# Convolution module with GLU, layer norms and a mixture-of-experts feed-forward layer

A Trainium2 kernel in raw Bass, and a series of changes to it. Each change is traced through the code, then its result is given.

The kernel multiplies the input by `w1` in high and low parts on PE, gates it on ACT and DVE, and runs a 31-tap depthwise convolution whose work is spread over DVE, ACT and Pool. It then normalises over channels, applies Silu, multiplies by `w2` into PSUM banks primed with bias and, for the second half of the tokens, scaled residual, normalises again and routes tokens to experts in quads. Weight chunks pass through `ring_r`: a raw slot, a high part copied by ACT and a low part subtracted by Pool or DVE. `running(j)` alternates the convolution sums between PSUM banks 7 and 6, while the rows of `terms` hold partial products and statistics. All order between engines comes from explicit semaphores, such as `w_hi`, `w_lo`, `w_used`, `taps`, `sums` and `var_in`.

## The inputs

The reference program's inputs, by name, type and shape:

~~~text
x: float32 [1, 256, 2048]
meta_tokens: float32 [16, 2048]
ln_mix_g: float32 [1, 2048]
ln_mix_b: float32 [1, 2048]
ln_ffn_g: float32 [1, 2048]
ln_ffn_b: float32 [1, 2048]
conv_pw1_w: float32 [1, 2048, 4096]
conv_pw1_b: float32 [1, 4096]
conv_dw_w: float32 [1, 31, 2048]
conv_dw_b: float32 [1, 2048]
conv_ln_g: float32 [1, 2048]
conv_ln_b: float32 [1, 2048]
conv_pw2_w: float32 [1, 2048, 2048]
conv_pw2_b: float32 [1, 2048]
mla_wdq: float32 [0, 2048, 512]
mla_q_norm_g: float32 [0, 512]
mla_wuq: float32 [0, 512, 3072]
mla_wdkv: float32 [0, 2048, 320]
mla_kv_norm_g: float32 [0, 256]
mla_wukv: float32 [0, 256, 4096]
mla_wo: float32 [0, 2048, 2048]
hgrn_w_in: float32 [0, 2048, 8192]
hgrn_lb_logits: float32 [1, 2048]
hgrn_norm_g: float32 [0, 128]
hgrn_wo: float32 [0, 2048, 2048]
router_w: float32 [2048, 32]
router_b: float32 [32]
moe_w_gate: float32 [1, 32, 2048, 512]
moe_w_up: float32 [1, 32, 2048, 512]
moe_w_down: float32 [1, 32, 512, 2048]
~~~

## The kernel

This version passes the check below. Parts that the changes do not touch are left out, as marked.

~~~python
import concourse.bass as bass
from concourse import mybir
from concourse.bass import ds
from contextlib import ExitStack
D = 2048
SEQ = 256
META = 16
LEN = META + SEQ
TAPS = 31
E = 32
GROUPS = 4
PER = E // GROUPS
FF = 512
P = 128
KT = D // P
TT = SEQ // P
SLOTS = 64
BLOCKS = SEQ // SLOTS
ALPHA = 2.0 ** 0.25
LN_EPS = 1e-5
PAD = TAPS - 1 - META
PAR = 5 + TAPS
RING = 12
RAW = 4
PARTS = 4
W1_CHUNKS = 2 * KT
W_CHUNKS = W1_CHUNKS + KT
QUAD = 4
QUADS = E // QUAD
PW2_LEAD = 2
MID_QUAD = 4
N_CONSTS = 9
BEGUN = 2
SUMMED = 4
DVE_TAPS = TAPS - BEGUN - SUMMED
WARM = 30
AFTER_LOGITS = 24
TERMS = 17
PAIR_OF = (0, 1, 2, 1)
TILE_OPS = DVE_TAPS + 3
SHIFT_TILES = 4
SHIFTED = ((0, 4),)
SQUARED = ((4, 8), (8, 12), (12, 14), (14, 15), (0, 4), (15, 16))
NORMED = ((0, 1), (1, 2), (2, 4), (4, 8), (8, 12), (12, 16))
def build(nc, xT_in, x_in, par_in, w1, w2, b2, ln1_g, ln1_b, ln2_g, ln2_b, rw_in, rb_in, wg, wu, wd, out):
    f32, bf16, u32, i32 = mybir.dt.float32, mybir.dt.bfloat16, mybir.dt.uint32, mybir.dt.int32
    f32r = mybir.dt.float32r
    ALU, ACT, AX = mybir.AluOpType, mybir.ActivationFunctionType, mybir.AxisListType
    ctx = ExitStack()
    with ctx:
        def sb(name, shape, dt=f32):
            return ctx.enter_context(nc.sbuf_tensor(name, shape, dt))
        def sem(name):
            return ctx.enter_context(nc.semaphore(name))
        def under(name, shape):
            with nc.sbuf_tensor(name, shape, f32r) as tensor:
                return tensor
        with nc.sbuf_tensor("ring_r", [P, RING, 2048], f32r) as ring_r, \
                nc.sbuf_tensor("xT_r", [P, KT, LEN], f32r) as xT_r:
# ... lines 60 to 68 left out
        conv = sb("conv", [P, KT, SEQ])
        x_hi = under("x_hi", [P, KT, LEN])
        h = sb("h", [P, TT, D])
        gain_bias_r = under("gain_bias_r", [P, 2, D])
        b2_rows = gain_bias_r[0:2, 1, :]
        ln_parts = gain_bias_r[:, 0, 0:4 * KT].rearrange("p (w a k) -> p w a k", w=2, a=2)
        h_lo_all = sb("h_lo_all", [P, 2, D])
        gain, bias = (conv[:, 8 * a:8 * a + 8, :].rearrange("p k t -> p (k t)") for a in range(2))
        gain_cols, bias_cols = sb("gain_cols", [P, KT]), sb("bias_cols", [P, KT])
        gain_k, bias_k = sb("gain_k", [P, KT]), sb("bias_k", [P, KT])
        row_sums = sb("row_sums", [P, 2, E])
        offset = sb("offset", [P, TT, E])
        par = sb("par", [P, KT * PAR])
        glu_sig = sb("glu_sig", [P, 2, LEN])
        u = sb("u", [P, 2, PAD + LEN])
        terms_r = under("terms_r", [P, TERMS, SEQ])
        terms = sb("terms", [P, TERMS, SEQ])
        mean_sb, rstd_c, var_c, newton = (terms[:, m, :] for m in range(TERMS - 4, TERMS))
        total_c, shift = terms[:, TERMS - 6, :], terms[:, TERMS - 5, :]
        minus_half = sb("minus_half", [P, TT])
        ones = sb("ones", [P, P])
        mean_w = sb("mean_w", [P, P])
        ident = sb("ident", [P, P])
        ident_alpha = sb("ident_alpha", [P, P])
        b2_cols = sb("b2_cols", [P, KT])
        b2_parts = sb("b2_parts", [P, 2, KT], f32r)
        ones_r = sb("ones_r", [64, P], f32r)
        before = sb("before", [P, P], bf16)
        ones_b = sb("ones_b", [P, P], bf16)
        rw = sb("rw", [P, KT * E])
        logit_parts = glu_sig[:, 0, 0:SEQ]
        norm_tmp = glu_sig[:, 1, 0:TT]
        rb = sb("rb", [P, E])
        stats = sb("stats", [P, TT, 4, 6])
        mv = sb("mv", [P, TT, 2])
        rstd = sb("rstd", [P, TT])
        score = sb("score", [P, TT, E])
# ... lines 106 to 130 left out
        def by_k(t, g):
            return h[:, t, g * 1024:(g + 1) * 1024].rearrange("p (n c) -> p c n", c=8)
# ... lines 133 to 141 left out
        ps = ctx.enter_context(nc.psum_tensor("ps", [P, 8, 512], f32))
        def running(j):
            bank = 7 - j % 2
            return ps[:, bank, 0:SEQ], ps[:, bank, SEQ:2 * SEQ]
        def products_of(j):
            return terms[:, SUMMED * (j % 2):SUMMED * (j % 2) + SUMMED, :]
# ... lines 148 to 159 left out
        SCALED_BANK = (6, 7, 3, 4)
        ROWS_BANK = (6, 2)
        ROWS_AT = (0, 32)
# ... lines 163 to 175 left out
        w_lo, w_lo_dve = sem("w_lo"), sem("w_lo_dve")
        w_used = sem("w_used")
        primed = sem("primed")
        s_hi_s, s_lo_s = sem("s_hi_s"), sem("s_lo_s")
        glu_s = sem("glu_s")
        made = sem("made")
        begun = sem("begun")
        taps = sem("taps")
        pool_terms = sem("pool_terms")
        pooled = sem("pooled")
        sums = sem("sums")
        kept = sem("kept")
        ones_r_s = sem("ones_r_s")
        b2_hi, b2_lo, b2_rows_s = sem("b2_hi"), sem("b2_lo"), sem("b2_rows_in")
        shift_ps, shifted = sem("shift_ps"), sem("shifted")
        centred = sem("centred")
        squared = sem("squared")
        var_in = sem("var_in")
        root = sem("root")
        var_ready = sem("var_ready")
        root_made = sem("root_made")
        pool_steps = sem("pool_steps")
        scaled = sem("scaled")
        silu_c = sem("silu_c")
        pw2 = sem("pw2")
        step = sem("step")
        cols_s = sem("cols_in")
        scaled_rw = sem("scaled_rw")
        rows_sum_in, sums_ps, sums_sb = sem("rows_sum_in"), sem("sums_ps"), sem("sums_sb")
        raw_0, raw_1 = sem("raw_0"), sem("raw_1")
        rows_ps = sem("rows_ps")
        ln_hi, ln_lo, ln_rows_s = sem("ln_hi"), sem("ln_lo"), sem("ln_rows_in")
        normed = sem("normed")
        hT_ps = sem("hT_ps")
        hT_sb = sem("hT_sb")
        h_hi_s, h_lo_s = sem("h_hi"), sem("h_lo")
        logits_T = sem("logits_T")
# ... lines 213 to 241 left out
        def wait(eng, s, value):
            if isinstance(value, int) and value <= 0:
                return
            eng.wait_ge(s, value)
        w1_v = w1.rearrange("(p k) n -> p k n", k=KT)
        DVE_LOWS = (1,)
        def low_made(eng, n):
            if isinstance(n, int) and n <= max(DVE_LOWS):
                if n in DVE_LOWS:
                    eng.wait_ge(w_lo_dve, DVE_LOWS.index(n) + 1)
                else:
                    eng.wait_ge(w_lo, n + 1 - sum(m < n for m in DVE_LOWS))
            else:
                eng.wait_ge(w_lo, n + 1 - len(DVE_LOWS))
        def raw_slot(n):
            return n % RAW
        def hi_slot(n):
            return RAW + 2 * (n % PARTS)
        def lo_slot(n):
            return RAW + 2 * (n % PARTS) + 1
# ... lines 262 to 264 left out
        LOADS = [("gate", 0, 0), ("up", 0, 2), ("gate", 1, 4), ("up", 1, 6), ("down", 0, 8), ("down", 1, 10)]
        def landed_before(s):
            return W_CHUNKS // RAW if s < RAW else 0
        def chunk_used(eng, s, items):
            if not (isinstance(items, int) and items <= 0):
                eng.wait_ge(freed[s], items)
        def last_use(kind, s):
            return s // 4 * 4 + 3 if kind != "down" else s + 1
        def in_halves(n):
            return isinstance(n, int) and n == 1
        def normed_in(k):
            return [a <= k < b for a, b in NORMED].index(True)
        def in_advance(n):
            return isinstance(n, int) and n == 2
        def n_is_first(n):
            return isinstance(n, int) and n == 0
        UP_END, DOWN_END = 7, 11
        def expert_of(m):
            return m % E
        def block_of(m):
            return m // E
        def load_quads(eng):
            eng.wait_ge(pairs_s, 1)
            return eng.value_load(quads_i[0:1, 0:1], min_val=QUADS, max_val=BLOCKS * QUADS)
        def load_last(eng):
            return eng.value_load(quads_i[0:1, 1:2], min_val=QUADS - 1, max_val=BLOCKS * QUADS - 1)
        def load_late(eng):
            return eng.value_load(quads_i[0:1, 3:4], min_val=MID_QUAD, max_val=(BLOCKS - 1) * QUADS + MID_QUAD)
        def load_late_adds(eng):
            return eng.value_load(quads_i[0:1, 4:5], min_val=16 * MID_QUAD - 8,
                                  max_val=16 * ((BLOCKS - 1) * QUADS + MID_QUAD) - 8)
        def load_last_adds(eng):
            return eng.value_load(quads_i[0:1, 2:3], min_val=16 * (QUADS - 1) - 8, max_val=16 * (BLOCKS * QUADS - 1) - 8)
        @block.sync
        def _(sp):
# ... lines 300 to 311 left out
            def pw2_chunk(k):
                n = W1_CHUNKS + k
                low_made(sp, n - RAW)
                sp.dma_start(ring[:, raw_slot(n), :], w2[k * P:(k + 1) * P, :]).then_inc(arrived[raw_slot(n)], 16)
# ... lines 316 to 319 left out
            for dst, src in ((gain_cols, ln1_g), (bias_cols, ln1_b)):
                sp.dma_start(dst[:, :], src.rearrange("o (k p) -> p (o k)", p=P),
                             allow_slow_non_contiguous=True).then_inc(cols_s, 16)
            for dst, src in ((gain_k, ln1_g), (bias_k, ln1_b)):
                sp.dma_start(dst[:, :].rearrange("p (g c) -> p g c", g=2),
# ... lines 325 to 331 left out
            for k in range(RAW):
                pw2_chunk(k)
            sp.wait_ge(w_used, W1_CHUNKS)
            sp.dma_start(h[:, :, :], x_in.rearrange("(t p) d -> p t d", p=P)).then_inc(x_s, 16)
            for k in range(RAW, KT - 1):
# ... lines 337 to 388 left out
            def quad(i):
                for q in range(QUAD):
                    expert_chunks(QUAD * i + q, expert_of(QUAD * i + q), q)
# ... lines 392 to 413 left out
        def _(pool):
            n_marks = [0]
            def mark(ins):
                n_marks[0] += 1
                ins.then_inc(marks, 1)
                pool.wait_ge(marks, n_marks[0])
            def const(ins):
                ins.then_inc(consts, 1)
# ... lines 422 to 439 left out
            def low(n, c):
                pool.wait_ge(w_hi, n + 1)
                nc.gpsimd.tensor_tensor(ring_r[:, lo_slot(c), :], ring[:, raw_slot(c), :],
                                        ring_r[:, hi_slot(c), :].bitcast(f32), ALU.subtract).then_inc(w_lo, 1)
            def pool_sum(tile, j):
                part = products_of(j)
                last = isinstance(tile, int) and tile == KT - 1
                pool.wait_ge(pool_terms, tile + 1)
                nc.gpsimd.tensor_tensor(part[:, 0:2, :], part[:, 0:2, :], part[:, 2:4, :], ALU.add
                                        ).then_inc(pool_steps, 1)
                pool.wait_ge(pool_steps, tile + 1)
                nc.gpsimd.tensor_tensor(part[:, 0, :], part[:, 0, :], part[:, 1, :], ALU.add
                                        ).then_inc(pool_steps if last else pooled, 1)
                if last:
                    pool.wait_ge(pool_steps, KT + 1)
                    nc.gpsimd.tensor_tensor(part[:, 0, :], part[:, 0, :], shift, ALU.subtract).then_inc(pooled, 1)
            def low_pass(i, tiles=4):
                for j in range(tiles):
                    low(8 * i + 2 * j + PARTS, 2 * j % 4)
                    low(8 * i + 2 * j + 1 + PARTS, (2 * j + 1) % 4)
                    pool_sum(4 * i + j, j)
            def shift_tiles(a, b):
                pool.wait_ge(kept, b)
                pool.wait_ge(shifted, 1)
                part = conv[:, a:b, :]
                nc.gpsimd.tensor_tensor(part, part, shift.rearrange("p (o t) -> p o t", o=1)
                                        .broadcast_to([P, b - a, SEQ]), ALU.subtract).then_inc(centred, 1)
            def inverse_root(count, dst, var):
                pool.wait_ge(var_ready, count)
                nc.gpsimd.tensor_tensor(dst, var, minus_half[:, 0:dst.shape[1]], ALU.pow).then_inc(root_made, 1)
            for n in range(PARTS):
                if n not in DVE_LOWS:
                    low(n, n)
            pool.wait_ge(b2_hi, 1)
            nc.gpsimd.tensor_tensor(b2_parts[:, 1, :], b2_cols[:, :], b2_parts[:, 0, :].bitcast(f32),
                                    ALU.subtract).then_inc(b2_lo, 1)
            with pool.Fori(0, KT // 4 - 1) as i:
                low_pass(i)
            low_pass(KT // 4 - 1, tiles=3)
            for a, b in SHIFTED:
                shift_tiles(a, b)
            pool_sum(KT - 1, 3)
            for n in range(W1_CHUNKS + 2, W_CHUNKS):
                low(n, n % 4)
            for t in range(TT):
                inverse_root(1 + t, rstd[:, t:t + 1], mv[:, t, 1:2])
            pool.wait_ge(primed, 1)
            for n in range(4):
                t, g = n % 2, n // 2
                part = slice(8 * g, 8 * g + 8)
                pool.wait_ge(h_hi_s, n + 1)
                nc.gpsimd.tensor_tensor(h_lo[:, t, part, :], by_k(t, g), h_hi[:, t, part, :].bitcast(f32),
                                        ALU.subtract).then_inc(h_lo_s, 1)
            inverse_root(1 + TT, rstd[:, :], mv[:, :, 1])
            pool.wait_ge(bias2_s, 16)
            for c in range(4):
                cols = slice(c * 512, (c + 1) * 512)
                pool.wait_ge(scaled_r, c + 1)
                nc.gpsimd.tensor_tensor(result[:, 1, cols], result[:, 1, cols], bias[:, cols], ALU.add
                                        ).then_inc(out_pool, 1)
        @block.scalar
        def _(act):
            def preload(func):
                act.preload_act_table(func)
            def high(n, c):
                act.wait_ge(arrived[raw_slot(c)], 16 * (n - c) // RAW + 16 * (c // RAW) + 16)
                wait(act, w_used, n - PARTS + 1)
                nc.scalar.activation(ring_r[:, hi_slot(c), :], ring[:, raw_slot(c), :], ACT.Copy
                                     ).then_inc(w_hi, 1)
            preload(ACT.Sigmoid)
            for half in range(2):
# ... lines 511 to 516 left out
            act.wait_ge(b2_s, 16)
            nc.scalar.activation(b2_parts[:, 0, :], b2_cols[:, :], ACT.Copy).then_inc(b2_hi, 1)
            act.wait_ge(par_s, 16)
            def gates_of(i):
                for j in range(4):
# ... lines 522 to 525 left out
                    def gate():
                        act.wait_ge(w_used, 2 * tile + 2)
                        wait(act, made, tile - 1)
                        nc.scalar.activation(glu_sig[:, j % 2, :], ps[:, 2 * PAIR_OF[j] + 1, 0:LEN], ACT.Sigmoid,
                                             bias=par[:, ds(at + 1, 1)]).then_inc(glu_s, 1)
# ... lines 531 to 535 left out
                    else:
                        high(2 * tile + PARTS, 2 * j + PARTS)
                        gate()
                        if isinstance(i, int) and tile == SHIFT_TILES + 1:
                            act.wait_ge(shift_ps, 1)
                            nc.scalar.activation(shift, ps_shift, ACT.Copy, scale=KT / SHIFT_TILES).then_inc(shifted, 1)
                    if not last and not first:
                        high(2 * tile + 1 + PARTS, 2 * j + 1 + PARTS)
# ... lines 544 to 564 left out
            def keep_before(i, j):
                tile = 4 * i + j - 1
                act.wait_ge(taps, tile * TILE_OPS + TILE_OPS)
                nc.scalar.activation(conv[:, ds(tile, 1), :].rearrange("p o t -> p (o t)"),
                                     running((j + 3) % 4)[1], ACT.Copy).then_inc(kept, 1)
            gates_of(0)
            act.wait_ge(consts, N_CONSTS)
            nc.scalar.activation(ones_r[:, :], ones[0:64, :], ACT.Copy).then_inc(ones_r_s, 1)
            gates_of(1)
            with act.Fori(2, KT // 4 - 1) as i:
                gates_of(i)
            gates_of(KT // 4 - 1)
            for c, (a, b) in enumerate(SQUARED):
                if (a, b) in SHIFTED:
                    act.wait_ge(centred, SHIFTED.index((a, b)) + 1)
                else:
                    act.wait_ge(taps, (b - 1) * TILE_OPS + DVE_TAPS + (3 if b < KT else 2))
                nc.scalar.activation(squares[:, a:b, :], conv[:, a:b, :], ACT.Square).then_inc(squared, 1)
                if c == 2:
                    high(W1_CHUNKS + 3, 3)
            preload(ACT.Sqrt)
            act.wait_ge(var_in, 1)
            nc.scalar.activation(rstd_c, var_c, ACT.Sqrt).then_inc(root, 1)
            preload(ACT.Silu)
            for k in range(KT):
                if k == NORMED[-1][0]:
                    high(W1_CHUNKS + PARTS, PARTS)
                act.wait_ge(scaled, normed_in(k) + 1)
                nc.scalar.activation(conv[:, k, :], conv[:, k, :], ACT.Silu,
                                     scale=par[:, k * PAR + 3:k * PAR + 4],
                                     bias=par[:, k * PAR + 4:k * PAR + 5]).then_inc(silu_c, 1)
            act.wait_ge(cols_s, 64)
            for w, cols in enumerate((gain_k, bias_k)):
                nc.scalar.activation(ln_parts[:, w, 0, :], cols[:, :], ACT.Copy).then_inc(ln_hi, 1)
            for n in range(W1_CHUNKS + PARTS + 1, W_CHUNKS):
                high(n, n)
            preload(ACT.Sigmoid)
            for n in range(4, 4 * TT):
                if n < 7:
                    act.wait_ge(pw2, n + 1)
                else:
# ... lines 606 to 608 left out
            for n in range(4):
                t, half = n // 2, n % 2
                act.wait_ge(hT_ps, n + 1)
                nc.scalar.activation(hT[:, 8 * half:8 * half + 8, t * P:(t + 1) * P],
                                     ps[:, 4 * t + 2 * half:4 * t + 2 * half + 2, :]
                                     .rearrange("p b (k c) -> p (b k) c", c=P), ACT.Copy).then_inc(hT_sb, 1)
            act.wait_ge(logits, 1)
            nc.scalar.activation(logit_parts[:, 0:P], ps[:, 0, 0:P], ACT.Copy).then_inc(logit_sb, 1)
            def high_rows(n):
                t, g = n % 2, n // 2
                act.wait_ge(normed, t + 1)
                nc.scalar.activation(h_hi[:, t, 8 * g:8 * g + 8, :], by_k(t, g), ACT.Copy).then_inc(h_hi_s, 1)
            high_rows(0)
            act.wait_ge(logit_sum, 1)
# ... lines 623 to 627 left out
            def copy_x(i):
                chunk_used(act, UP_END, QUAD * i)
                for b in range(8):
                    act.wait_ge(x_ps, 8 * i + b + 1)
                    for k in (2 * b, 2 * b + 1):
                        ins = nc.scalar.activation(xgT[:, k, :, :].rearrange("p i s -> p (i s)"),
                                                   ps_x[:, b % 2, k % 2 * 256:(k % 2 + 1) * 256], ACT.Identity,
                                                   scale=gain_k[:, k:k + 1], bias=bias_k[:, k:k + 1])
                    ins.then_inc(x_sb, 1)
# ... lines 637 to 676 left out
            act.wait_ge(end_y[1], 3)
            nc.scalar.activation(ps_gain[:, 2, :], gain[:, 2 * 512:3 * 512], ACT.Copy).then_inc(gain_ps, 1)
            act.wait_ge(rstd_2, 1)
            for c in range(4):
                act.wait_ge(centred_g, c + 1)
                part = result[:, 1, c * 512:(c + 1) * 512]
                nc.scalar.activation(part, part, ACT.Copy, scale=rstd[:, 1:2]).then_inc(scaled_r, 1)
        @block.vector
        def _(dve):
            n_step, n_root = [0], [0]
            def done(ins):
                n_step[0] += 1
                ins.then_inc(step, 1)
                dve.wait_ge(step, n_step[0])
            def inverse_root(root, var, tmp):
                tmp = tmp[:, 0:1]
                n_root[0] += 1
                dve.wait_ge(root_made, n_root[0])
                refine(root, var, tmp)
            def refine(root, var, tmp, signal=None):
                done(nc.vector.tensor_tensor(tmp, root, root, ALU.mult))
                done(nc.vector.tensor_tensor(tmp, tmp, var, ALU.mult))
                done(nc.vector.tensor_scalar(tmp, tmp, -0.5, 1.5, ALU.mult, ALU.add))
                ins = nc.vector.tensor_tensor(root, root, tmp, ALU.mult)
                if signal is None:
                    done(ins)
                else:
                    ins.then_inc(signal, 1)
            done(nc.vector.memset(u[:, :, 0:PAD], 0.0))
            for half in range(2):
# ... lines 707 to 710 left out
                for n in DVE_LOWS if half == 1 else ():
                    dve.wait_ge(w_hi, n + 1)
                    nc.vector.tensor_tensor(ring_r[:, lo_slot(n), :], ring[:, raw_slot(n), :],
                                            ring_r[:, hi_slot(n), :].bitcast(f32), ALU.subtract).then_inc(w_lo_dve, 1)
            dve.wait_ge(par_s, 16)
            def make_u(tile):
                j = tile % 4
                dve.wait_ge(glu_s, tile + 1)
                nc.vector.scalar_tensor_tensor(
                    out=u[:, tile % 2, PAD:PAD + LEN], in0=ps[:, 2 * PAIR_OF[j], 0:LEN],
                    scalar=par[:, tile * PAR:tile * PAR + 1], in1=glu_sig[:, tile % 2, :],
                    op0=ALU.add, op1=ALU.mult).then_inc(made, 1)
            def conv_tile(tile):
                at = tile * PAR
# ... lines 725 to 728 left out
                for k in range(DVE_TAPS):
                    dst = sums_ab[k % 2]
                    if k > 1:
                        dve.wait_ge(taps, count + k - 1)
                    nc.vector.scalar_tensor_tensor(out=dst, in0=u[:, tile % 2, k:k + SEQ],
                                                   scalar=par[:, at + 5 + k:at + 6 + k], in1=dst,
                                                   op0=ALU.mult, op1=ALU.add).then_inc(taps, 1)
                if tile + 1 < KT:
                    make_u(tile + 1)
                rest = products_of(tile)[:, 0, :]
                dve.wait_ge(pooled, tile + 1)
                dve.wait_ge(taps, count + DVE_TAPS)
                nc.vector.tensor_tensor(rest, sums_ab[0], rest, ALU.add).then_inc(taps, 1)
                dve.wait_ge(taps, count + DVE_TAPS + 1)
                if tile == KT - 1:
                    nc.vector.tensor_tensor(conv[:, tile, :], sums_ab[1], rest, ALU.add).then_inc(taps, 1)
                    return
                nc.vector.tensor_tensor(sums_ab[1], sums_ab[1], rest, ALU.add).then_inc(taps, 1)
                dve.wait_ge(taps, count + DVE_TAPS + 2)
                if tile >= SHIFT_TILES:
                    dve.wait_ge(shifted, 1)
                    nc.vector.tensor_tensor(conv[:, tile, :], sums_ab[1], shift, ALU.subtract).then_inc(taps, 1)
                elif tile == 0:
                    nc.vector.tensor_copy(total_c, sums_ab[1]).then_inc(taps, 1)
                else:
                    nc.vector.tensor_tensor(total_c, sums_ab[1], total_c, ALU.add).then_inc(taps, 1)
            make_u(0)
            for tile in range(KT):
                conv_tile(tile)
            def over_tiles(row, a, b):
                return row.rearrange("p (o t) -> p o t", o=1).broadcast_to([P, b - a, SEQ])
            def centre_tiles(c):
                a, b = NORMED[c]
                dve.wait_ge(centred, len(SHIFTED))
                part = conv[:, a:b, :]
                done(nc.vector.tensor_tensor(part, part, over_tiles(mean_sb, a, b), ALU.subtract))
            def scale_tiles(c):
                a, b = NORMED[c]
                part = conv[:, a:b, :]
                nc.vector.tensor_tensor(part, part, over_tiles(rstd_c, a, b), ALU.mult).then_inc(scaled, 1)
            def split_tiles(c):
                a, b = NORMED[c]
                dve.wait_ge(silu_c, b)
                nc.vector.tensor_copy(s_hi[:, a:b, :], conv[:, a:b, :]).then_inc(s_hi_s, 1)
                dve.wait_ge(s_hi_s, c + 1)
                nc.vector.tensor_tensor(s_lo[:, a:b, :], conv[:, a:b, :], s_hi[:, a:b, :].bitcast(f32),
                                        ALU.subtract).then_inc(s_lo_s, 1)
            dve.wait_ge(sums, 1)
            done(nc.vector.tensor_copy(mean_sb, ps_mean))
            done(nc.vector.tensor_tensor(newton, ps_mean, mean_sb, ALU.mult))
            dve.wait_ge(sums, 2)
            nc.vector.scalar_tensor_tensor(out=var_c, in0=ps_var, scalar=LN_EPS, in1=newton,
                                           op0=ALU.add, op1=ALU.subtract).then_inc(var_in, 1)
            for c in range(2):
                centre_tiles(c)
            dve.wait_ge(root, 1)
            done(nc.vector.reciprocal(rstd_c, rstd_c))
            refine(rstd_c, var_c, newton)
            for c in range(2):
                scale_tiles(c)
            split_tiles(0)
            for c in range(2, len(NORMED)):
                centre_tiles(c)
                scale_tiles(c)
                split_tiles(c - 1)
            split_tiles(len(NORMED) - 1)
            dve.wait_ge(rw_s, 16)
            dve.wait_ge(cols_s, 64)
            rw_k = rw[:, :].rearrange("p (k e) -> p k e", e=E)
            for cols, dst in ((bias_cols, bias_rw.rearrange("p (k e) -> p k e", e=E)), (gain_cols, rw_k)):
                nc.vector.tensor_tensor(dst, rw_k, cols[:, :].rearrange("p (k o) -> p k o", o=1)
                                        .broadcast_to([P, KT, E]), ALU.mult).then_inc(scaled_rw, 1)
            dve.wait_ge(scaled_rw, 2)
            for a, part in enumerate((bias_rw, rw[:, :])):
                nc.vector.tensor_reduce(row_sums[:, a, :], part.rearrange("p (k e) -> p e k", e=E), AX.X,
                                        ALU.add).then_inc(rows_sum_in, 1)
# ... lines 805 to 808 left out
            def norm_stats(t):
                for c in range(4 if t == 0 else 0):
                    cols = slice(c * 512, (c + 1) * 512)
                    dve.wait_ge(pw2, c + 1)
                    nc.vector.scalar_tensor_tensor(out=h[:, 0, cols], in0=h[:, 0, cols], scalar=ALPHA, in1=ps[:, c, :],
                                                   op0=ALU.mult, op1=ALU.add).then_inc(raw_0, 1)
                for c in range(4):
                    dve.wait_ge((raw_0, raw_1)[t], c + 1)
# ... lines 817 to 820 left out
            def logit_offset(t):
                inverse_root(rstd[:, t:t + 1], mv[:, t, 1:2], norm_tmp)
                done(nc.vector.tensor_scalar(offset[:, t, :], row_sums[:, 1, :], mv[:, t, 0:1], rstd[:, t:t + 1],
                                             ALU.mult, ALU.mult))
                done(nc.vector.tensor_tensor(offset[:, t, :], row_sums[:, 0, :], offset[:, t, :], ALU.subtract))
            def normalise(t):
                dve.wait_ge(hT_ps, 2 + 2 * t)
                nc.vector.tensor_scalar(h[:, t, :], h[:, t, :], mv[:, t, 0:1], rstd[:, t:t + 1],
                                        ALU.subtract, ALU.mult).then_inc(normed, 1)
            norm_stats(0)
            dve.wait_ge(sums_ps, 1)
# ... lines 832 to 889 left out
            def pick_slots(i, rank=rank):
                wait(dve, x_ps, 8 * i)
                wait(dve, weighted, i)
                nc.vector.tensor_tensor(
                    pick[:, :, :, :],
                    slot_no[:, ds(block_of(QUAD * i), 1), :].rearrange("p (o i) s -> p o i s", o=1)
                    .broadcast_to([P, TT, QUAD, SLOTS]),
                    rank[:, :, ds(expert_of(QUAD * i), QUAD)].rearrange("p t (i o) -> p t i o", o=1)
                    .broadcast_to([P, TT, QUAD, SLOTS]), ALU.is_equal).then_inc(picked_s, 1)
# ... lines 899 to 931 left out
            def add_rows(adds, banks, skip_last=False):
                for k in banks:
                    if skip_last and k % 4 == 3:
                        continue
                    dve.wait_ge(add_ps, adds + k + 1)
                    part = h[:, k // 4, k % 4 * 512:(k % 4 + 1) * 512]
                    nc.vector.tensor_tensor(part, part, ps_add[:, k % 2, :], ALU.add).then_inc(added, 1)
            def scale_rows(half):
                dve.wait_ge(rows_ps, half + 1)
                part = h[:, :, half * 1024:(half + 1) * 1024]
                gain_1, bias_1 = (ps[:, bank:bank + 2, :].rearrange("p (o b) n -> p o (b n)", o=1)
                                  .broadcast_to([P, TT, 1024]) for bank in ROWS_BANK)
                nc.vector.scalar_tensor_tensor(out=part, in0=part, scalar=ALPHA, in1=gain_1,
                                               op0=ALU.mult, op1=ALU.mult).then_inc(total_0, 1)
                dve.wait_ge(total_0, 2 * half + 1)
                nc.vector.scalar_tensor_tensor(out=part, in0=bias_1, scalar=ALPHA, in1=part,
                                               op0=ALU.mult, op1=ALU.add).then_inc(total_0, 1)
                dve.wait_ge(total_0, 2 * half + 2)
            def quad(i, ends=False, adds=None):
# ... lines 951 to 954 left out
                nc.vector.tensor_tensor(
                    pick_w[:, :, :, :], pick[:, :, :, :].bitcast(f32),
                    weight[:, :, ds(expert_of(QUAD * i), QUAD)].rearrange("p t (i o) -> p t i o", o=1)
                    .broadcast_to([P, TT, QUAD, SLOTS]), ALU.mult).then_inc(weighted, 1)
                if isinstance(i, int):
                    dve.wait_ge(h_lo_s, 4)
# ... lines 961 to 965 left out
                for q in range(QUAD):
# ... lines 967 to 971 left out
                    up = 256 - q % 2 * 256
                    nc.vector.tensor_tensor(mid, act_sb, ps_gu[:, up:up + 256], ALU.mult).then_inc(mid_done, 1)
                    if combines:
                        add_rows((adds, 16 * i)[q // 2], range(0, 4), skip_last=ends and q == 2)
# ... lines 976 to 1006 left out
            def end_rows(c):
                dve.wait_ge(end_ps, c + 1)
                nc.vector.tensor_copy(y[SLOTS:P, c * 512 + 256:(c + 1) * 512], ps_y[SLOTS:P, c % 2, 0:256]
                                      ).then_inc(end_y[1], 1)
# ... lines 1011 to 1034 left out
            def centre(t, c):
                cols = slice(c * 512, (c + 1) * 512)
                src, by = (h[:, t, cols], ps_gain[:, c, :]) if c < 3 else (ps_end[:, t, :], gain[:, cols])
                return nc.vector.scalar_tensor_tensor(
                    out=ps[:, SCALED_BANK[c], :] if t == 0 else result[:, 1, cols], in0=src,
                    scalar=mv[:, t, 0:1], in1=by, op0=ALU.subtract, op1=ALU.mult)
# ... lines 1041 to 1051 left out
            for c in range(5):
                if c < 4:
                    centre(0, c).then_inc(centred_0, 1)
                if c > 0:
                    cols = slice((c - 1) * 512, c * 512)
                    dve.wait_ge(centred_0, c)
                    nc.vector.scalar_tensor_tensor(out=result[:, 0, cols], in0=ps[:, SCALED_BANK[c - 1], :],
                                                   scalar=rstd[:, 0:1], in1=bias[:, cols],
                                                   op0=ALU.mult, op1=ALU.add).then_inc(out_dve, 1)
        @block.tensor
        def _(pe):
            def pw1_part(n, c, bank, part, ks):
                w_part, x_part = ((0, x_hi), (0, x_lo), (1, x_hi))[part]
                w = ring_r[:, (hi_slot(c), lo_slot(c))[w_part], :].rearrange("p (k n) -> p k n", k=KT)
                if part == 0:
                    pe.wait_ge(w_hi, n + 1)
                if part == 2:
                    low_made(pe, n)
                for k in ks:
                    mm = nc.tensor.matmul(ps[:, bank, 0:LEN], w[:, k, :], x_part[:, k, :],
                                          start=(part == 0 and k == 0), stop=(part == 2 and k == KT - 1))
                return mm
            def shift_mean():
                pe.wait_ge(consts, N_CONSTS)
                pe.wait_ge(made, 3)
                pe.wait_ge(glu_s, 3)
                pe.wait_ge(taps, SHIFT_TILES * TILE_OPS)
                nc.tensor.matmul(ps_shift, mean_w[:, :], total_c, start=True, stop=True).then_inc(shift_ps, 1)
            def pw1_pass(i, begin=0, shift_at=None):
                for c in range(begin, 8):
# ... lines 1082 to 1103 left out
            with pe.Fori(2, KT // 4) as i:
                pw1_pass(i)
            def prime_bias(bank):
                nc.tensor.matmul(ps[:, bank, :], ones_r[0:2, :], b2_rows[:, bank % 4 * 512:(bank % 4 + 1) * 512],
                                 start=True, stop=False)
            def prime_x(bank):
                return nc.tensor.matmul(ps[:, bank, :], ident_alpha[:, :],
                                        h[:, bank // 4, bank % 4 * 512:(bank % 4 + 1) * 512], start=False, stop=False)
            def squares_part(c):
                pe.wait_ge(squared, c + 1)
                for k in range(*SQUARED[c]):
                    mm = nc.tensor.matmul(ps_var, mean_w[:, :], squares[:, k, :], start=(k == SQUARED[0][0]),
                                          stop=(k == KT - 1))
                return mm
            def mean_part(k):
                pe.wait_ge(taps, k * TILE_OPS + DVE_TAPS + (3 if k < KT - 1 else 2))
                return nc.tensor.matmul(ps_mean, mean_w[:, :], conv[:, k, :], start=(k == SHIFT_TILES),
                                        stop=(k == KT - 1))
            def keep_warm(bank, count):
                slot = hi_slot(W1_CHUNKS)
                pe.wait_ge(w_hi, W1_CHUNKS + 1)
                for _ in range(count):
                    nc.tensor.matmul(ps[:, bank, :], ring_r[:, slot, 0:P], ring_r[:, slot, 0:512], start=True, stop=True)
            pe.wait_ge(consts, N_CONSTS)
            pe.wait_ge(made, KT - 1)
            pe.wait_ge(b2_rows_s, 32)
            pe.wait_ge(ones_r_s, 1)
            for bank in range(2):
                prime_bias(bank)
            for k in range(SHIFT_TILES, KT - 1):
                mean_part(k)
            pe.wait_ge(made, KT)
            for bank in range(2, 4):
                prime_bias(bank)
            for c in range(5):
                squares_part(c)
            pe.wait_ge(x_s, 16)
            keep_warm(7, 5)
            mean_part(KT - 1).then_inc(sums, 1)
            squares_part(5).then_inc(sums, 1)
            for bank in (7, 6):
                prime_bias(bank)
                prime_x(bank)
            pe.wait_ge(var_in, 1)
            keep_warm(4, 3)
            for bank in (4, 5):
                prime_bias(bank)
                mm = prime_x(bank)
            mm.then_inc(primed, 1)
            def pw2_part(t, k):
                n = W1_CHUNKS + k
                parts = ((s_hi, hi_slot(n)), (s_lo, hi_slot(n)), (s_hi, lo_slot(n)))
                order = [(part, nb) for nb in range(4) for part in range(3)] if k == KT - 1 \
                    else [(part, nb) for part in range(3) for nb in range(4)]
                for at, (part, nb) in enumerate(order):
                    if t == 0 and (part, nb) == (1, 0):
                        pe.wait_ge(s_lo_s, normed_in(k) + 1)
                    if t == 0 and (part, nb) == (2, 0):
                        low_made(pe, n)
                    s_part, slot = parts[part]
                    mm = nc.tensor.matmul(ps[:, 4 * t + nb, :], s_part[:, k, t * P:(t + 1) * P],
                                          ring_r[:, slot, nb * 512:(nb + 1) * 512],
                                          start=False, stop=(k == KT - 1 and part == 2))
                    if k == KT - 1 and part == 2 and at < len(order) - (1 if t == 1 else 0):
                        mm.then_inc(pw2, 1)
                return mm
            for step_k in range(KT + PW2_LEAD):
                if step_k < KT:
                    k = step_k
                    pe.wait_ge(s_hi_s, normed_in(k) + 1)
                    pe.wait_ge(w_hi, W1_CHUNKS + k + 1)
                    pw2_part(0, k)
                if step_k == KT:
                    pe.wait_ge(raw_0, 1)
                    pe.wait_ge(rows_sum_in, 2)
                    nc.tensor.matmul(ps_sums, ones[:, :], row_sums[:, :, :].rearrange("p a e -> p (a e)"),
                                     start=True, stop=True).then_inc(sums_ps, 1)
                if step_k >= PW2_LEAD:
                    k = step_k - PW2_LEAD
                    pw2_part(1, k).then_inc(w_used, 1)
            def keep_clock(count):
                for _ in range(count):
                    mm = nc.tensor.matmul(ps[:, 3, 0:P], ones[:, :], ones[:, :], start=True, stop=True)
                return mm
# ... lines 1188 to 1226 left out
            def rows_part(half):
                pe.wait_ge(ln_rows_s, 128)
                pe.wait_ge(pairs_s, 1)
                wait(pe, total_0, 2 * half)
                for at, bank in zip(ROWS_AT, ROWS_BANK):
                    for nb in range(2):
                        cols = slice(half * 1024 + nb * 512, half * 1024 + (nb + 1) * 512)
                        mm = nc.tensor.matmul(ps[:, bank + nb, :], ones_r[at:at + 2, :], rows_r[at:at + 2, cols],
                                              start=True, stop=True)
                mm.then_inc(rows_ps, 1)
            def landed(s, n):
                pe.wait_ge(arrived[s], 16 * (landed_before(s) + n) + 16)
            def combine(rows, pairs, adds, banks):
                pe.wait_ge(y_sb[0], rows)
                pe.wait_ge(y_sb[1], rows)
                pe.wait_ge(pT_sb, pairs)
                for k in banks:
                    t, cb = k // 4, k % 4
                    wait(pe, added, adds + max(k - 1, 0))
                    nc.tensor.matmul(ps_add[:, k % 2, :], pickT[:, t, :], y[:, cb * 512:(cb + 1) * 512],
                                     start=True, stop=True).then_inc(add_ps, 1)
            def combine_last(rows, pairs, adds, banks):
                pe.wait_ge(y_sb[0], rows)
# ... lines 1250 to 1260 left out
            def prime_end(adds):
                pe.wait_ge(added, adds)
                for t in range(TT):
                    nc.tensor.matmul(ps_end[:, t, :], ident[:, :], h[:, t, 3 * 512:4 * 512], start=True, stop=False)
# ... lines 1265 to 1280 left out
            def end_combine(c, adds):
                pe.wait_ge(end_y[0], c + 1)
                pe.wait_ge(end_y[1], c + 1)
                for t in range(TT):
                    if c < 3:
                        pe.wait_ge(added, adds + 2 * max(c - 1, 0) + (t + 1 if c else 0))
                    nc.tensor.matmul(ps_add[:, t, :] if c < 3 else ps_end[:, t, :], pickT[:, t, :],
                                     y[:, c * 512:(c + 1) * 512], start=(c < 3), stop=True).then_inc(add_ps, 1)
            def quad(i, ends=False, adds=None):
                if adds is None:
# ... lines 1291 to 1403 left out
def kernel(**inputs):
# ... lines 1405 to 1423 left out
    args = [nc.dram_tensor(n, a.shape, _mybir.dt.from_np(a.dtype), kind="ExternalInput").ap()
            for n, a in arrays.items()]
    out = nc.dram_tensor("out", (SEQ, D), _mybir.dt.float32, kind="ExternalOutput").ap()
# ... lines 1427 to 1430 left out
~~~

## The check

Each version is built for the chip and then run in the instruction-level simulator with its race detector on. The run must end, and the outputs must be finite and agree with the reference within bounds. A version can fail by a data race (a PSUM bank conflict among them), a semaphore race, a deadlock, NaN or inf, wrong values, a read of memory that it has not written, or a refusal by the build. The simulator fills memory that was never written with NaN and refuses most reads of bytes that still belong to an earlier tile.

## Change 1, to the kernel above

~~~diff
--- before.py
+++ after.py
@@ -1119,11 +1119,6 @@
                 pe.wait_ge(taps, k * TILE_OPS + DVE_TAPS + (3 if k < KT - 1 else 2))
                 return nc.tensor.matmul(ps_mean, mean_w[:, :], conv[:, k, :], start=(k == SHIFT_TILES),
                                         stop=(k == KT - 1))
-            def keep_warm(bank, count):
-                slot = hi_slot(W1_CHUNKS)
-                pe.wait_ge(w_hi, W1_CHUNKS + 1)
-                for _ in range(count):
-                    nc.tensor.matmul(ps[:, bank, :], ring_r[:, slot, 0:P], ring_r[:, slot, 0:512], start=True, stop=True)
             pe.wait_ge(consts, N_CONSTS)
             pe.wait_ge(made, KT - 1)
             pe.wait_ge(b2_rows_s, 32)
@@ -1138,14 +1133,13 @@
             for c in range(5):
                 squares_part(c)
             pe.wait_ge(x_s, 16)
-            keep_warm(7, 5)
+            prime_bias(7)
+            prime_x(7)
             mean_part(KT - 1).then_inc(sums, 1)
             squares_part(5).then_inc(sums, 1)
-            for bank in (7, 6):
-                prime_bias(bank)
-                prime_x(bank)
+            prime_bias(6)
+            prime_x(6)
             pe.wait_ge(var_in, 1)
-            keep_warm(4, 3)
             for bank in (4, 5):
                 prime_bias(bank)
                 mm = prime_x(bank)
~~~

The change deletes `keep_warm` and its two calls, and primes bank 7 with `prime_bias(7)` and `prime_x(7)` before `mean_part(KT - 1)` instead of after `squares_part(5)`. Two things are to be checked: whether every earlier access to bank 7 of `ps` is complete before `prime_bias(7)` writes it, and whether the remaining waits cover all that the deleted `w_hi` wait ordered.

`running(j)` puts even tiles in bank 7 and odd tiles in bank 6, so tile 14 uses bank 7 last. `TILE_OPS` is 28, and `mean_part(14)` waits for `taps` 14*28 + 25 + 3 = 420, which covers all of tile 14's DVE instructions. ACT's `keep_before` copies are covered by a chain: `kept` 4, then `centred`, then the fifth `Square`, then `squared` 5 in `squares_part(4)`. All of this precedes `prime_bias(7)`. The deleted `keep_warm(7, 5)` overwrote the whole of `ps[:, 7, :]` at this very place, in the middle of the sums in `ps_mean` and `ps_var`, so neither is in bank 7, and the primed value stands until `pw2_part(1, k)` adds to it.

`keep_warm` waited for `w_hi` 33 because it read `ring_r` slot 4. The primes read `ones_r`, `b2_rows`, `ident_alpha` and `h`, and the waits on `ones_r_s`, `b2_rows_s`, `consts` and `x_s` still stand above them. `pw2_part(0, 0)` reads slot 4 behind its own `pe.wait_ge(w_hi, W1_CHUNKS + k + 1)`, also 33. Banks 4 and 5 stay behind `var_in`.

Verdict: it passes the check.

Result: the version passed the check.

## Change 2, on top of change 1

This one passes the check and is taken as given; later changes start from it.

~~~diff
--- before.py
+++ after.py
@@ -84,7 +84,7 @@
         terms_r = under("terms_r", [P, TERMS, SEQ])
         terms = sb("terms", [P, TERMS, SEQ])
         mean_sb, rstd_c, var_c, newton = (terms[:, m, :] for m in range(TERMS - 4, TERMS))
-        total_c, shift = terms[:, TERMS - 6, :], terms[:, TERMS - 5, :]
+        minus_root, total_c, shift = (terms[:, m, :] for m in range(TERMS - 7, TERMS - 4))
         minus_half = sb("minus_half", [P, TT])
         ones = sb("ones", [P, P])
         mean_w = sb("mean_w", [P, P])
@@ -191,7 +191,7 @@
         centred = sem("centred")
         squared = sem("squared")
         var_in = sem("var_in")
-        root = sem("root")
+        mean_2, root, root_2 = sem("mean_2"), sem("root"), sem("root_2")
         var_ready = sem("var_ready")
         root_made = sem("root_made")
         pool_steps = sem("pool_steps")
@@ -455,9 +455,13 @@
                     nc.gpsimd.tensor_tensor(part[:, 0, :], part[:, 0, :], shift, ALU.subtract).then_inc(pooled, 1)
             def low_pass(i, tiles=4):
                 for j in range(tiles):
+                    first = isinstance(i, int) and i + j == 0
+                    if first:
+                        pool_sum(0, 0)
                     low(8 * i + 2 * j + PARTS, 2 * j % 4)
                     low(8 * i + 2 * j + 1 + PARTS, (2 * j + 1) % 4)
-                    pool_sum(4 * i + j, j)
+                    if not first:
+                        pool_sum(4 * i + j, j)
             def shift_tiles(a, b):
                 pool.wait_ge(kept, b)
                 pool.wait_ge(shifted, 1)
@@ -473,7 +477,8 @@
             pool.wait_ge(b2_hi, 1)
             nc.gpsimd.tensor_tensor(b2_parts[:, 1, :], b2_cols[:, :], b2_parts[:, 0, :].bitcast(f32),
                                     ALU.subtract).then_inc(b2_lo, 1)
-            with pool.Fori(0, KT // 4 - 1) as i:
+            low_pass(0)
+            with pool.Fori(1, KT // 4 - 1) as i:
                 low_pass(i)
             low_pass(KT // 4 - 1, tiles=3)
             for a, b in SHIFTED:
@@ -582,9 +587,13 @@
                 nc.scalar.activation(squares[:, a:b, :], conv[:, a:b, :], ACT.Square).then_inc(squared, 1)
                 if c == 2:
                     high(W1_CHUNKS + 3, 3)
-            preload(ACT.Sqrt)
+                if c == len(SQUARED) - 2:
+                    preload(ACT.Abs_reciprocal_sqrt)
             act.wait_ge(var_in, 1)
-            nc.scalar.activation(rstd_c, var_c, ACT.Sqrt).then_inc(root, 1)
+            nc.scalar.activation(rstd_c, var_c, ACT.Abs_reciprocal_sqrt).then_inc(root, 1)
+            act.wait_ge(root, 1)
+            nc.scalar.activation(newton, rstd_c, ACT.Square).then_inc(root_2, 1)
+            nc.scalar.activation(minus_root, rstd_c, ACT.Copy, scale=-0.5).then_inc(root_2, 1)
             preload(ACT.Silu)
             for k in range(KT):
                 if k == NORMED[-1][0]:
@@ -781,9 +790,11 @@
                                            op0=ALU.add, op1=ALU.subtract).then_inc(var_in, 1)
             for c in range(2):
                 centre_tiles(c)
-            dve.wait_ge(root, 1)
-            done(nc.vector.reciprocal(rstd_c, rstd_c))
-            refine(rstd_c, var_c, newton)
+            dve.wait_ge(root_2, 1)
+            done(nc.vector.tensor_tensor(newton, newton, var_c, ALU.mult))
+            dve.wait_ge(root_2, 2)
+            done(nc.vector.scalar_tensor_tensor(out=rstd_c, in0=newton, scalar=-3.0, in1=minus_root,
+                                                op0=ALU.add, op1=ALU.mult))
             for c in range(2):
                 scale_tiles(c)
             split_tiles(0)
~~~

## Change 3, on top of change 2

~~~diff
--- before.py
+++ after.py
@@ -784,7 +784,7 @@
                                         ALU.subtract).then_inc(s_lo_s, 1)
             dve.wait_ge(sums, 1)
             done(nc.vector.tensor_copy(mean_sb, ps_mean))
-            done(nc.vector.tensor_tensor(newton, ps_mean, mean_sb, ALU.mult))
+            dve.wait_ge(mean_2, 1)
             dve.wait_ge(sums, 2)
             nc.vector.scalar_tensor_tensor(out=var_c, in0=ps_var, scalar=LN_EPS, in1=newton,
                                            op0=ALU.add, op1=ALU.subtract).then_inc(var_in, 1)
~~~

The change replaces the DVE product that writes the squared mean into `newton` with a wait on `mean_2`. Two things are to be checked: whether some instruction increments `mean_2` so that the DVE wait can end, and whether `newton` holds the squared mean when the `var_c` instruction reads it.

The name `mean_2` enters with the version it starts from, whose diff declares it in `mean_2, root, root_2 = sem("mean_2"), sem("root"), sem("root_2")` and attaches no `.then_inc(mean_2, 1)` to any instruction. This diff adds only `dve.wait_ge(mean_2, 1)`. The count is 0 against a wait for 1. DVE passes `sums` 1, finishes the copy into `mean_sb` and stops there.

The `var_c` instruction behind that wait is the one that raises `var_in`. ACT therefore stops at `act.wait_ge(var_in, 1)`, ahead of `root`, `root_2` and every Silu. PE stops at its own `pe.wait_ge(var_in, 1)`, before banks 4 and 5, so `primed` stays 0. ACT's `high(W1_CHUNKS + PARTS, PARTS)` also lies behind `var_in`, so Pool's `low` for chunk 36 never sees `w_hi` 37. No engine can move another.

There is a second fault. The removed product filled `newton` for `var_c`, and the printed later writes of `newton` are behind `var_in`, so the squared mean would be missing. That read is never reached, because the wait precedes it.

Verdict: it deadlocks.

Result: the version deadlocked.

~~~text
DeadlockException: Deadlock detected!
simulate(): machine quiescent with 41 timeline(s) still parked — deadlock:
  core 0 I-1212: parked on SemWait { wait: SyncWait { sync_type: semaphore, id: 162, ant_name: Some("var_in"), wait_mode: sem_ge_imm, wait_value: Some(1), wait_reg: None }, receive_overhead_ns: 8 }
  core 0 I-1214: parked on DeviceAcquire { device: Engine { engine: Activation, component: WAIT_STAGE }, role: OTHER, parts: DeviceParts { mask: 65535, mode: 0 } }
  core 0 I-1215: parked on DeviceAcquire { device: Engine { engine: Activation, component: WAIT_STAGE }, role: OTHER, parts: DeviceParts { mask: 65535, mode: 0 } }
  core 0 I-1216: parked on DeviceAcquire { device: Engine { engine: Activation, component: WAIT_STAGE }, role: OTHER, parts: DeviceParts { mask: 65535, mode: 0 } }
[cut]
~~~

## Change 4, on top of change 2

~~~diff
--- before.py
+++ after.py
@@ -191,7 +191,7 @@
         centred = sem("centred")
         squared = sem("squared")
         var_in = sem("var_in")
-        mean_2, root, root_2 = sem("mean_2"), sem("root"), sem("root_2")
+        root, root_2 = sem("root"), sem("root_2")
         var_ready = sem("var_ready")
         root_made = sem("root_made")
         pool_steps = sem("pool_steps")
@@ -455,13 +455,9 @@
                     nc.gpsimd.tensor_tensor(part[:, 0, :], part[:, 0, :], shift, ALU.subtract).then_inc(pooled, 1)
             def low_pass(i, tiles=4):
                 for j in range(tiles):
-                    first = isinstance(i, int) and i + j == 0
-                    if first:
-                        pool_sum(0, 0)
                     low(8 * i + 2 * j + PARTS, 2 * j % 4)
                     low(8 * i + 2 * j + 1 + PARTS, (2 * j + 1) % 4)
-                    if not first:
-                        pool_sum(4 * i + j, j)
+                    pool_sum(4 * i + j, j)
             def shift_tiles(a, b):
                 pool.wait_ge(kept, b)
                 pool.wait_ge(shifted, 1)
~~~

The change removes the unused semaphore `mean_2` and the special case for tile 0 in `low_pass`, so each tile runs its two `low` calls before its `pool_sum`. Two things are to be checked: whether ACT can raise `w_hi` for tile 0's `low` calls before `pool_sum(0, 0)` has run, and whether `pooled` and `pool_steps` keep the counts their waiters expect.

`low_pass(0)` now begins with `low(4, 0)` and `low(5, 1)`, which wait for `w_hi` 5 and 6. ACT's `high` for chunks 4 and 5 waits for `w_used` 1 and 2, raised when PE has finished chunks 0 and 1. Pool makes the low part of chunk 0 before `low_pass(0)`, and DVE makes that of chunk 1. No step of this chain uses tile 0's sum. The order is also the one that the head kernel's `low_pass` gives in pass 0 of its loop, against the same `gates_of`.

`pool_sum(0, 0)` waits for `pool_terms` 1, raises `pool_steps` to 1, waits for that 1 and raises `pooled` to 1. The `low` calls signal `w_lo` alone, so moving them changes neither count. Tiles 0 to 3, 4 to 11, 12 to 14 and then 15 each add one to `pooled`, against `dve.wait_ge(pooled, tile + 1)`. Tile 15 brings `pool_steps` to 16 and 17, which meets the wait for `KT + 1`. `mean_2` had no increment and no wait to lose.

Verdict: it passes the check.

Result: the version passed the check.
